# A change to a kernel

A Trainium2 kernel in Tile. Each change is traced through the code before it is run; then its result is given, and at the end why.

## The inputs

From the reference program:

~~~python
D_MODEL = 1024
BATCH = 1
SEQ = 128
DEPTH = 2
DEC_BATCH = 1
DEC_SEQ = 256
PAST_LEN = 128
F32 = jnp.float32
GRID_W = 64
N_EVEN = (DEPTH + 1) // 2
N_ODD = DEPTH // 2
HEAD_DIM = 64
ROPE_BASE = 10000.0
Q_BLOCK = 128
MASK_VALUE = -1e30
F_FLOOR = 1e-30
A_HEADS = 8
A_KV = 2
WINDOW = 128
B_HEADS = 4
B_DK = 128
B_DV = 128
B_CHUNK = 16
C_HEADS = 8
C_Q_LORA = 384
C_KV_LORA = 256
C_NOPE = 64
C_ROPE = 32
C_V = 64
D_HEADS = 8
D_KV = 4
MIX = A_HEADS * HEAD_DIM + B_HEADS * B_DV
D_FF = -(-8 * D_MODEL // (3 * 256)) * 256
EVEN_SIZES = (A_HEADS * HEAD_DIM, A_KV * HEAD_DIM, A_KV * HEAD_DIM,
              B_HEADS * B_DK, B_HEADS * B_DV, B_HEADS * B_DK, B_HEADS * B_DK, B_HEADS * B_DV)
ODD_SIZES = (C_Q_LORA, C_KV_LORA, C_ROPE, D_HEADS * HEAD_DIM, D_KV * HEAD_DIM, D_KV * HEAD_DIM)
EVEN_SPLIT = tuple(int(i) for i in np.cumsum(EVEN_SIZES)[:-1])
ODD_SPLIT = tuple(int(i) for i in np.cumsum(ODD_SIZES)[:-1])
EVEN_IN = int(sum(EVEN_SIZES))
~~~

The reference program's inputs, by name, type and shape:

~~~text
x_prompt: float32 [1, 128, 1024]
x_sample: float32 [1, 256, 1024]
cache_a_k: float32 [1, 1, 128, 2, 64]
cache_a_v: float32 [1, 1, 128, 2, 64]
state_b: float32 [1, 1, 2, 4, 128, 128]
cache_c_kv: float32 [1, 1, 128, 256]
cache_c_pe: float32 [1, 1, 128, 32]
cache_d_k: float32 [1, 1, 128, 4, 64]
cache_d_v: float32 [1, 1, 128, 4, 64]
c: float32 [1, 1024]
c_ctx: float32 [1024]
w_ada: float32 [2, 1024, 6144]
b_ada: float32 [2, 6144]
ln_g: float32 [2, 2, 1024]
ln_b: float32 [2, 2, 1024]
w_in_ab: float32 [1, 1024, 3328]
a_sink: float32 [1, 8]
b_lb: float32 [1, 2, 512]
b_gnorm: float32 [1, 128]
w_in_cd: float32 [1, 1024, 1696]
c_q_norm: float32 [1, 384]
c_kv_norm: float32 [1, 256]
c_w_q_up: float32 [1, 384, 768]
c_w_kv_up: float32 [1, 256, 1024]
d_q_norm: float32 [1, 64]
d_k_norm: float32 [1, 64]
w_out: float32 [2, 1024, 1024]
w_ffn_gate: float32 [2, 1024, 2816]
w_ffn_up: float32 [2, 1024, 2816]
w_ffn_down: float32 [2, 2816, 1024]
~~~

## The kernel

This version passes the check below. Parts that the changes do not touch are left out, as marked.

~~~python
from contextlib import ExitStack, contextmanager
import numpy as np
import concourse.bass as bass
import concourse.tile as tile
from concourse import mybir
from concourse._compat import with_exitstack
F32 = mybir.dt.float32
F32R = mybir.dt.float32r
U8 = mybir.dt.uint8
AF = mybir.ActivationFunctionType
ALU = mybir.AluOpType
AX = mybir.AxisListType
PSUM = bass.MemoryType.PSUM
DRAM = bass.MemoryType.DRAM
ET = mybir.EngineType
ORDERED = {ET.PE, ET.Activation, ET.DVE, ET.Pool}
P = 128
D = 1024
KD = 8
NTOK = 384
DFF = 2816
# ... lines 22 to 30 stand in the diff
ORDER = ((0, 1, 2, 3, 4, 5, 6, 7), (4, 5, 6, 7, 0, 1, 2, 3))
@with_exitstack
def tile_backbone_step(ctx, tc, I, O):
    nc = tc.nc
    (y_prompt, y_sample, o_ak, o_av, o_state, o_ckv, o_cpe, o_dk, o_dv) = O
    const = ctx.enter_context(tc.tile_pool(name="const", bufs=1))
    wraw = ctx.enter_context(tc.tile_pool(name="wraw", bufs=3))
    whl = ctx.enter_context(tc.tile_pool(name="whl", bufs=3))
    adap = ctx.enter_context(tc.tile_pool(name="adap", bufs=2))
    adas = ctx.enter_context(tc.tile_pool(name="adas", bufs=1))
    psa = ctx.enter_context(tc.tile_pool(name="psa", bufs=1, space=PSUM))
    dram = ctx.enter_context(tc.tile_pool(name="dram", bufs=1, space=DRAM))
    psum = {}
    def pst(name):
        return psum["ps"].tile([P, 512], F32, tag="ps", name=name)
    def pjt(name):
        return psum["pj"].tile([P, 512], F32, tag="pj", name=name)
    def lvt(name):
        return psum["lv"].tile([P, 512], F32, tag="lv", name=name)
    def pat(name):
        return psa.tile([P, 512], F32, tag="psa", name=name)
    def open_psum(n_ps, n_pj=0, n_lv=0):
        es = ExitStack()
        for k, n in (("lv", n_lv), ("ps", n_ps), ("pj", n_pj)):
            if n:
                psum[k] = es.enter_context(tc.tile_pool(name=k, bufs=n, space=PSUM))
        return es
    dma = nc.sync.dma_start
    @contextmanager
    def ahead(part, more=0):
        with tc.high_priority(offset=AHEAD[part] + more):
            yield
    ident = const.tile([P, P], F32, name="ident")
    nc.scalar.dma_start(out=ident, in_=I["k_ident"])
    cond = adas.tile([P, 256], F32, tag="row", name="cond")[0:16, 0:P]
    nc.scalar.dma_start(out=cond[0:8, :], in_=I["c_ctx"].rearrange("(k p) -> k p", p=P))
    nc.scalar.dma_start(out=cond[8:16, :], in_=I["c"].rearrange("a (k p) -> (a k) p", p=P))
    nc.scalar.activation(cond, cond, AF.Silu)
    p0 = psa.tile([P, 512], F32, tag="psa", name="p_cond")
    nc.tensor.transpose(p0[:, 0:16], cond, ident[0:16, 0:16])
    cT = const.tile([P, KD, 16, 2], F32, name="cT")
    nc.vector.tensor_copy(
        out=cT, in_=p0[:, 0:16].rearrange("p (c k) -> p k c", c=2).unsqueeze(2).to_broadcast([P, KD, 16, 2]))
# ... lines 74 to 81 left out
    xd = dram.tile([3, P, D], F32, name="xd")
# ... lines 83 to 86 left out
    def wload(src, kk, n, pool=None, tag="w", part="w"):
        with ahead(part):
            raw = wraw.tile([P, kk, n], F32, tag="wr", name="wr")
# ... lines 90 to 107 left out
    def load_consts():
# ... lines 109 to 115 left out
        for name, sh in (("rope", [P, 2, 2, 64]), ("ropec", [P, 2, 2, 32])):
# ... lines 117 to 154 left out
    def ada_bias(l, c):
        bias = adas.tile([P, 256], F32, tag="bias", name="ada_b")
        src = I["b_ada"][l:l + 1, c * D:(c + 1) * D].rearrange("a (h g n) -> a g h n", h=2, g=4)
# ... lines 158 to 183 left out
    def ada_chunk(l, c):
        acc = ada_acc()
        bias = ada_bias(l, c)
        for k in range(KD):
            raw = adap.tile([P, 2, 512], F32, tag="ar", name="ar")
            dma(out=raw, in_=I["w_ada"][l, k * P:(k + 1) * P, c * D:(c + 1) * D].rearrange("p (h n) -> p h n", h=2))
            ada_mm(acc, cTv[:, k, :], raw, k == 0, k == KD - 1)
        ada_end(l, c, acc, bias)
    def ada_steps(l, c, on_pe, pool, later):
        bias = ada_bias(l, c)
        acc = None
        if on_pe:
            acc = ada_acc()
            for k in range(KD):
                raw = adap.tile([P, 2, 512], F32, tag="ar", name="ar")
                dma(out=raw, in_=I["w_ada"][l, k * P:(k + 1) * P, c * D:(c + 1) * D].rearrange("p (h n) -> p h n", h=2))
# ... lines 200 to 203 left out
        for h in range(2):
            part = [pool.tile([P, 1, 512], F32, tag="part", bufs=3, name="part") for i in range(2)]
            for k in range(0, KD, 2):
                raw = adap.tile([P, 2, 512], F32, tag="ar", name="ar")
                dma(out=raw, in_=I["w_ada"][l, k * P:(k + 2) * P, c * D + h * 512:c * D + (h + 1) * 512].rearrange(
                    "(k p) n -> p k n", p=P))
                for j, i in ((0, 0), (0, 1), (1, 0), (1, 1)):
                    with ahead("adav1" if later else "adav"):
                        sc, dst = cT[:, k + j, 0, i:i + 1], part[i][:, 0]
                        if k + j == 0:
                            nc.vector.tensor_scalar(out=dst, in0=raw[:, j], scalar1=sc, scalar2=None, op0=ALU.mult)
                        else:
                            nc.vector.scalar_tensor_tensor(out=dst, in0=raw[:, j], scalar=sc, in1=dst,
# ... lines 217 to 230 left out
    def mod_scalars(l, s):
        gp = const.tile([P, KD, 2], F32, name=f"gp{l}{s}")
        bp = const.tile([P, KD, 2], F32, name=f"bp{l}{s}")
        sc = modT[l][:, 3 * s + 1].rearrange("p g j c -> p (g j) c")
        sh = modT[l][:, 3 * s].rearrange("p g j c -> p (g j) c")
        if (l, s) == (0, 0):
            return sc, sh
        i = 2 * l + s - 1
        lnT = C["lnT"]
        nc.vector.tensor_tensor(out=gp, in0=sc, in1=lnT[:, 0, i].unsqueeze(2).to_broadcast([P, KD, 2]), op=ALU.mult)
        nc.vector.tensor_tensor(out=bp, in0=sc, in1=lnT[:, 1, i].unsqueeze(2).to_broadcast([P, KD, 2]), op=ALU.mult)
        nc.vector.tensor_tensor(out=bp, in0=bp, in1=sh, op=ALU.add)
        return gp, bp
    def ada_first(u, raws, bias):
        ws = []
        for kq in range(4):
            raw = raws().rearrange("p (k a n) -> p k a n", k=2, a=2)
            src = I["w_ada"][0, kq * 256:(kq + 1) * 256, 0:2 * D].rearrange("(k p) (a n) -> p k a n", p=P, a=2)
# ... lines 249 to 268 left out
    def to_fm(pool, xn, t, gp, bp, light):
        cnd = min(t, 1)
        h32, hs, ls = [], [], []
        for hf, bank in ((0, pjt if t == 0 else pst), (1, pst)):
            ptv = bank("tp").rearrange("p (j n) -> p j n", j=4)
# ... lines 274 to 279 left out
            for j in range(4):
                k = 4 * hf + j
                sc, sh = gp[:, k, cnd:cnd + 1], bp[:, k, cnd:cnd + 1]
                if not light and hf == 1:
                    nc.vector.tensor_scalar(out=h32[hf][:, j, :], in0=ptv[:, j, :], scalar1=sc, scalar2=sh,
                                            op0=ALU.mult, op1=ALU.add)
                else:
                    nc.scalar.activation(h32[hf][:, j, :], ptv[:, j, :], AF.Identity, bias=sh, scale=sc)
# ... lines 288 to 298 left out
    def proj_parts(src, n, bank=None):
# ... lines 300 to 302 left out
        def part(t, u):
            if t not in acc:
                acc[t] = (bank or pjt)(f"pj{t}")
# ... lines 306 to 311 left out
    def proj_all(w, c0, n, bank=None):
        acc, part, load = proj_parts(lambda ks: w[ks, c0:c0 + n], n, bank)
        for u in range(4):
            load(u)
            for t in range(3):
                part(t, u)
        return acc
    def proj_tm(w, c0, n, evac):
        acc = proj_all(w, c0, n)
        for t in range(3):
            evac(t, acc[t])
    def proj_fm(w, c0, evac, bank=None, *mid):
        acc = [(bank or pjt)(f"pf{j}") for j in range(2)]
# ... lines 325 to 368 left out
    def out_second(w, order, i, pool, tag, part):
        return wload(w[order[i] * P:(order[i] + 2) * P, 512:D], 2, 512, pool, tag, part)
    def boundary(b1, x_t, l, s, lhsH, lhsL, order, w, nxt, xsrc, last, first=None, tail2=None, nxt_part=None):
        nk = len(order)
        TAIL = 4
        with ExitStack() as es:
            nbw = 6 if first and first[1] is None else 4
            bw = [es.enter_context(tc.tile_pool(name=f"bndw{i}", bufs=1)) for i in range(nbw)]
            b2 = es.enter_context(tc.tile_pool(name="bnd2", bufs=2))
            gb = b1.tile([P, 2, D], F32, tag="gb", name="gb")
            gd = gate_d[l, s].rearrange("i h g n -> i (h g n)")
            h0, h1 = slice(0, 512), slice(512, D)
            parts = [[h0, h1], [h0, h1], [h0, slice(512, 768), slice(768, D)]]
            acc = [[None] * len(p) for p in parts]
            ws = {}
            def step(t, i, q):
# ... lines 385 to 388 left out
                if acc[t][q] is None:
                    acc[t][q] = pjt("o") if q == 0 else (tail2 if tail2 and q == 2 else pst)("o")
                mm3(acc[t][q][:, 0:cs.stop - cs.start], lhsH(k)[:, tok(t)], lhsL(k)[:, tok(t)],
                    hi[:, cs.start - c0:cs.stop - c0], lo[:, cs.start - c0:cs.stop - c0], i == 0, i == nk - 1)
            def load(i, *a):
                k = order[i]
                hi, lo = wload(w[k * P:(k + 1) * P, :], 1, D, *a)
                ws[i, 0] = hi[:, 0], lo[:, 0], 0
            def rest():
                for c in range(2):
                    dma(out=gb[:, c, :], in_=gd[c:c + 1, :].to_broadcast([P, D]))
# ... lines 400 to 441 left out
            def norm(t):
                r = x_t[t]
                with ahead("chain"):
# ... lines 445 to 458 left out
            if last:
                lnb = [adap.tile([P, 2, 512], F32, tag="ar", name="lnb").rearrange("p k n -> p (k n)") for _ in range(2)]
                dma(out=lnb[0], in_=I["ln_g"][l, s:s + 1, :].to_broadcast([P, D]))
                dma(out=lnb[1], in_=I["ln_b"][l, s:s + 1, :].to_broadcast([P, D]))
                with tc.manual_schedule(engines=ORDERED):
                    def fin(f, t, *a):
# ... lines 465 to 469 left out
                    fin(finish_pool, 0, 0, 512)
                    fin(finish_pool, 0, 512, 768)
# ... lines 472 to 474 left out
                    fin(finish_pool, 0, 768, D)
                    fin(finish_pool, 1, 0, 256)
# ... lines 477 to 479 left out
                    fin(finish_pool, 1, 256, 512)
                    fin(finish_pool, 1, 512, 768)
                    f = [fin(finish_dve, *a) for a in ((1, 768, D), (2, 0, 512), (2, 512, D))]
                    for i in (1, 2, 1, 2, 0, 0):
                        next(f[i], None)
            else:
                part, pload = nxt_part
                with tc.manual_schedule(engines=ORDERED):
# ... lines 488 to 513 left out
                    lnb = b1.tile([P, 2, D], F32, tag="gb", name="lnb")
                    dma(out=lnb[:, 0, :], in_=I["ln_g"][l, s:s + 1, :].to_broadcast([P, D]))
                    dma(out=lnb[:, 1, :], in_=I["ln_b"][l, s:s + 1, :].to_broadcast([P, D]))
                    for t in range(3):
                        finish_x(t, x_t[t], (lnb[:, 0, :], lnb[:, 1, :]), s == 1)
    def neg_max(A, nm, mx, heads, col):
        if A.sink:
            nc.vector.scalar_tensor_tensor(out=nm, in0=mx, scalar=-A.scale, in1=C["nsink"][:, heads], op0=ALU.mult,
                                           op1=ALU.min)
        elif A.nh > 1:
            nc.vector.tensor_tensor(out=nm, in0=mx, in1=A.nsc[:, heads, col], op=ALU.mult)
        else:
            nc.vector.tensor_scalar(out=nm, in0=mx, scalar1=A.nsc[:, 0, col:col + 1], scalar2=None, op0=ALU.mult)
    def score_scale(A, h, col):
        return A.scale if A.sink else A.sc[:, h % A.nh, col:col + 1]
    def inv_sums(M, A, sm, nm, sink, n):
        if A.sink:
            es = M.sm.tile([P, n], F32, tag=f"es{n}", name="es")
            nc.vector.tensor_tensor(out=es.rearrange("p (a b) -> p a b", a=2), in0=nm, in1=sink, op=ALU.add)
            nc.scalar.activation(es, es, AF.Exp)
            nc.vector.tensor_tensor(out=sm, in0=sm, in1=es, op=ALU.add)
# ... lines 535 to 537 left out
    def pair_1(M, i, A):
        pr = [M.tile("pr", F32).rearrange("p (t k) -> p t k", t=2) for _ in range(2)]
# ... lines 540 to 543 left out
        for qt in range(2):
            s_ = [pst("s")[:, :NTOK] for _ in range(2)]
            A.s(s_, i, qt)
            for a in range(2):
                nc.vector.tensor_reduce(out=mx[:, qt, a:a + 1], in_=s_[a], op=ALU.max, axis=AX.X)
            neg_max(A, nm[:, qt], mx[:, qt], heads, 1 + qt)
            for a in range(2):
                nc.scalar.activation(pr[a][:, qt, :], s_[a], AF.Exp, bias=nm[:, qt, a:a + 1],
                                     scale=score_scale(A, 2 * i + a, 1 + qt),
                                     accum_out=sm[:, 2 * qt + a:2 * qt + a + 1])
        sink = C["sink"][:, heads].unsqueeze(1).to_broadcast([P, 2, 2]) if A.sink else None
        rd = inv_sums(M, A, sm, nm, sink, 4)
        for qt in range(2):
            for a in range(2):
                nc.gpsimd.tensor_scalar(out=pr[a][:, qt, :], in0=pr[a][:, qt, :],
                                        scalar1=rd[:, 2 * qt + a:2 * qt + a + 1], scalar2=1.0, op0=ALU.mult, op1=ALU.mult)
        return pr
# ... lines 561 to 569 left out
    def pair_2(M, i, A, pr):
        pt = {}
        for g, parts in enumerate((((0, 0), (0, 1)), ((1, 0), (1, 1)), ((0, 2), (1, 2)))):
            tp = pst("pt").rearrange("p (b q) -> p b q", b=2)
            to = M.tile("pt", F32).rearrange("p (b q) -> p b q", b=2)
            for b, (a, kc) in enumerate(parts):
                for qt in range(2):
                    nc.tensor.transpose(tp[:, b, qt * P:(qt + 1) * P], pr[a][:, qt, kc * P:(kc + 1) * P], ident)
                pt[a, kc] = to[:, b, :]
            evac((g + i) % 2, to, tp)
        ov = A.bank("ov")[:, 0:256]
        for kc in range(3):
            for a in range(2):
                nc.tensor.matmul(ov[64 * a:64 * a + 64], A.v(kc + 1, 2 * i + a), pt[a, kc], start=(kc == 0),
                                 stop=(kc == 2))
        put(ov.unsqueeze(1), A.c0 + i, 1, slice(P, NTOK))
    def prompt_1(M, _, A):
        s_ = [pst("s").rearrange("p (h k) -> p h k", h=4) for _ in range(2)]
        A.sp(s_)
        pr = [M.tile("pr", F32)[:, 0:512].rearrange("p (h k) -> p h k", h=4) for _ in range(2)]
        mx = M.sm.tile([P, 2, 4], F32, tag="mx8", name="mx")
        sm = M.sm.tile([P, 8], F32, tag="sm8", name="sm")
        nm = M.sm.tile([P, 2, 4], F32, tag="nm8", name="nm")
        for a in range(2):
            nc.vector.tensor_reduce(out=mx[:, a], in_=s_[a], op=ALU.max, axis=AX.X)
            neg_max(A, nm[:, a], mx[:, a], slice(a, 8, 2), 0)
            for i in range(4):
                nc.scalar.activation(pr[a][:, i, :], s_[a][:, i, :], AF.Exp, bias=nm[:, a, i:i + 1],
                                     scale=score_scale(A, 2 * i + a, 0), accum_out=sm[:, 4 * a + i:4 * a + i + 1])
        sink = C["sink"].rearrange("p (i a) -> p a i", a=2) if A.sink else None
        rd = inv_sums(M, A, sm, nm, sink, 8)
        for a in range(2):
            nc.gpsimd.tensor_tensor(out=pr[a], in0=pr[a], in1=rd[:, 4 * a:4 * a + 4].unsqueeze(2).to_broadcast([P, 4, P]),
                                    op=ALU.mult)
        return pr
    def prompt_2(M, _, A, pr):
        pt = []
        for a in range(2):
            tp = pst("pt").rearrange("p (h q) -> p h q", h=4)
            for i in range(4):
                nc.tensor.transpose(tp[:, i, :], pr[a][:, i, :], ident)
            pt.append(M.tile("pt", F32).rearrange("p (h q) -> p h q", h=4))
            evac(a, pt[a], tp)
        ov = A.bank("ov").rearrange("p (h q) -> p h q", h=4)
        for i in range(4):
            for a in range(2):
                nc.tensor.matmul(ov[64 * a:64 * a + 64, i, :], A.v(0, 2 * i + a), pt[a][:, i, :], start=True, stop=True)
        put(ov, A.c0, 4, slice(0, P))
    def pair_scores(outs, q, k, stop):
        for a in range(2):
            rows = slice(64 * a, 64 * a + 64)
            nc.tensor.matmul(outs[a], q[rows], k[rows], start=True, stop=stop)
    def attention(M, A):
        work = [(prompt_1, prompt_2, 0)] + [(pair_1, pair_2, i) for i in range(4)]
        prev = None
        for f1, f2, h in work:
            pr = f1(M, h, A)
            if prev:
                prev[0](M, prev[1], A, prev[2])
            prev = (f2, h, pr)
            yield
        prev[0](M, prev[1], A, prev[2])
        yield
    def drain(*gens):
        gens = list(gens)
        while gens:
            for g in list(gens):
                if next(g, 1):
                    gens.remove(g)
    def rope_apply(M, x, nh, hd, tab, tt, dst, dup, tag="t2"):
        q = hd // 4
        t2f = M.tile(tag, F32)[:, 0:nh * hd].rearrange("p (h d) -> p h d", h=nh)
        xv = x.rearrange("p h (b k q) -> p h b k q", b=2, k=2)
        t2 = t2f.rearrange("p h (b k q) -> p h b k q", b=2, k=2)
        sv = tab[:, tt, 1, :].rearrange("p (b k q) -> p b k q", b=2, k=2)
        for k in range(2):
            nc.gpsimd.tensor_tensor(out=t2[:, :, :, k, :], in0=xv[:, :, :, 1 - k, :],
                                    in1=sv[:, :, k, :].unsqueeze(1).to_broadcast([P, nh, 2, q]), op=ALU.mult)
        nc.vector.tensor_tensor(out=x, in0=x, in1=tab[:, tt, 0, :].unsqueeze(1).to_broadcast([P, nh, hd]), op=ALU.mult)
        if dup:
            for d, sl in dst:
                n = sl.stop - sl.start
                nc.vector.tensor_tensor(out=d, in0=x[:, sl].unsqueeze(2).to_broadcast([P, n, 2, hd]),
                                        in1=t2f[:, sl].unsqueeze(2).to_broadcast([P, n, 2, hd]), op=ALU.add)
        else:
            nc.vector.tensor_tensor(out=dst, in0=x, in1=t2f, op=ALU.add)
    def dups(M, nh):
        r = []
        for h0 in range(0, nh, 4):
            n = min(4, nh - h0)
            r.append((M.tile("t2", F32)[:, 0:n * P].rearrange("p (h a d) -> p h a d", h=n, a=2), slice(h0, h0 + n)))
        return r
    def dup_or_rope(M, t, x, nh, tab):
        ds = dups(M, nh)
        if t:
            rope_apply(M, x, nh, 64, tab, t - 1, ds, True)
            return ds
        for d, sl in ds:
            nc.scalar.activation(d, x[:, sl].unsqueeze(2).to_broadcast([P, sl.stop - sl.start, 2, 64]), AF.Copy)
        return ds
    def turn_q(x, qT, tk):
        tp = pst("tq").rearrange("p (i t) -> p i t", i=4)
        for i in range(4):
            nc.tensor.transpose(tp[:, i, :], x[:, 2 * i:2 * i + 2, :].rearrange("p a d -> p (a d)"), ident)
        nc.scalar.activation(qT[:, :, tk], tp, AF.Copy)
    def turn_k(ds, kT, tk, bank=pst):
        for d, sl in ds:
            n = sl.stop - sl.start
            tp = bank("tk").rearrange("p (h t) -> p h t", h=4)
# ... lines 679 to 682 left out
    class Att:
        def __init__(self, s, sp, v, c0, scale=None, sink=False, sc=None, nsc=None, nh=1, bank=pst):
            self.bank = bank
            self.s, self.sp, self.v, self.c0, self.scale, self.sink = s, sp, v, c0, scale, sink
            self.sc, self.nsc, self.nh = sc, nsc, nh
    class Slots:
        def __init__(self, es, spec):
            self.pools = {}
            for tag, (n, w) in spec.items():
                self.pools[tag] = (es.enter_context(tc.tile_pool(name="m_" + tag, bufs=n)), w)
            self.sm = es.enter_context(tc.tile_pool(name="smm", bufs=2))
            self.one = self.pools["one"][0]
        def tile(self, tag, dt):
            p, w = self.pools[tag]
            return p.tile([P, w], dt, tag=tag, name=tag)
    def mixer_ab():
# ... lines 699 to 701 left out
        es = ExitStack()
        M = Slots(es, {"one": (1, 0), "pr": (4, 768), "pt": (6, 512), "qS": (2, 1536), "f": (1, 1536),
                       "X": (4, 1664), "at": (2, 768), "vB": (2, 768), "kq": (3, 768), "t2": (5, 512),
# ... lines 705 to 722 left out
        def ev_f(pr, d, X, f):
            def ev(j, acc):
                c = slice(4 * d + 2 * pr + j, 4 * d + 2 * pr + j + 1)
# ... lines 726 to 734 left out
        def hg_proj(pr):
            q, X, f = hg_tiles("qS")
            proj_fm(w, 768 + 256 * pr, ev_q(q))
            proj_fm(w, 1792 + 256 * pr, ev_f(pr, 0, X, f))
            proj_fm(w, 2304 + 256 * pr, ev_f(pr, 1, X, f))
# ... lines 740 to 744 left out
            AT = M.tile("at", F32).rearrange("p (b t) -> p b t", b=6)
# ... lines 746 to 788 left out
        def hg_out(pr, X, AT, eb, vB):
# ... lines 790 to 792 left out
            S0 = M.tile("t2", F32).rearrange("p (j d v) -> p j d v", j=2, d=2)
            S1 = M.tile("t2", F32).rearrange("p (j d v) -> p j d v", j=2, d=2)
            for d in range(2):
                dma(out=S0[:, :, d, :], in_=I["state_b"][0, 0, d, 2 * pr:2 * pr + 2].rearrange("h k v -> k h v"))
            so = M.tile("t2", F32).rearrange("p (j d v) -> p j d v", j=2, d=2)
            for j in range(2):
# ... lines 799 to 801 left out
                kt = M.tile("t2", F32).rearrange("p (i d) -> p i d", i=4)
# ... lines 803 to 811 left out
            for d in range(2):
                dma(out=o_state[0, 0, d, 2 * pr:2 * pr + 2].rearrange("h k v -> k h v"), in_=so[:, :, d, :])
# ... lines 814 to 832 left out
            def gate(gB):
                for t in range(3):
# ... lines 835 to 838 left out
                    sl = (slice(None), slice(4 + 2 * pr, 6 + 2 * pr), slice(t * P, (t + 1) * P))
# ... lines 840 to 843 left out
        def raws():
            turn[0] += 1
            i = turn[0] % 5
            if i > 2:
                return adap.tile([P, D], F32, tag="ar", name="ar0")
            return M.one.tile([P, D], F32, tag=f"kv{i}", name="ar1")
        xh = {}
        xq = [M.tile("qS", F32).rearrange("p (u j n) -> p u j n", u=2, j=2) for _ in range(2)]
        xT = [xq[u // 2][:, u % 2] for u in range(4)]
        def x_load(u):
            xh[u] = M.tile("pr", F32).rearrange("p (t n) -> p t n", t=3)
# ... lines 855 to 857 left out
        def x_turn(k0, k1):
            for k in range(k0, k1):
                tp = pst("xtp")
# ... lines 861 to 868 left out
        def h_part(u):
            for j in range(2):
                k = 2 * u + j
                h32 = M.sm.tile([P, NTOK], F32, tag="sg", name="h32")
                for cnd, sl in ((0, slice(0, P)), (1, slice(P, NTOK))):
                    sc, sh = modT[0][:, 1, u, j, cnd:cnd + 1], modT[0][:, 0, u, j, cnd:cnd + 1]
                    C["h1"] = nc.scalar.activation(hH[:, k, sl], xT[u][:, j, sl], AF.Identity, bias=sh, scale=sc)
                    nc.vector.tensor_scalar(out=h32[:, sl], in0=xT[u][:, j, sl], scalar1=sc, scalar2=sh,
                                            op0=ALU.mult, op1=ALU.add)
                C["h0"] = nc.vector.tensor_tensor(out=hL[:, k, :], in0=h32, in1=hH[:, k, :].bitcast(F32), op=ALU.subtract)
        w0 = {}
        def proj_load(u):
            ks = slice(u * 256, (u + 1) * 256)
            w0[u] = (wload(w[ks, 768:1024], 2, 256, part="w0"),
                     wload((w[ks, 1792:2048], w[ks, 2304:2560]), 2, 512, part="w0"))
        def proj_part(u, i, js):
            hi, lo = w0[u][min(i, 1)]
            for j in js:
                if u == 0:
                    acc0[i, j] = (pjt if i < 2 and (i, j) != (1, 1) else pst)("a0")
# ... lines 889 to 896 left out
        for g in range(4):
            src = I["b_ada"][0:1, (g // 2) * D:(g // 2 + 1) * D].rearrange("a (u j n) -> a u j n", u=4, j=2)
            nc.scalar.dma_start(out=bias[32 * g:32 * g + 32], in_=src[:, :, g % 2, :].to_broadcast([32, 4, P]))
        with tc.manual_schedule(engines={ET.SP, ET.PE}):
# ... lines 901 to 926 left out
            stg = lambda sh, dt, n: M.tile("t2", dt)[:, 0:sh[1] * sh[2]].rearrange("p (a b) -> p a b", a=sh[1])
            load_masks(stg, M.one)
# ... lines 929 to 935 left out
        qT = M.tile("qS", F32).rearrange("p (i t) -> p i t", i=4)
        kT = M.one.tile([P, 2, 512], F32, tag="kv0", name="kT")
        vA = M.one.tile([P, 4, 2, 64], F32, tag="kv2", name="vA")
        def a_ctx():
            kcx = dups(M, 2)
            for i in range(2):
                dma(out=kcx[0][0][:, :, i, :], in_=I["cache_a_k"][0, 0])
            dma(out=vA[:, 3], in_=I["cache_a_v"][0, 0])
            turn_k(kcx, [kT], slice(384, 512))
        def evac_q(t, acc):
            x = M.tile("t2", F32).rearrange("p (h d) -> p h d", h=8)
            nc.scalar.activation(x, acc.rearrange("p (h d) -> p h d", h=8), AF.Copy)
            if t:
                rope_apply(M, x, 8, 64, C["rope"], t - 1, x, False)
            turn_q(x, qT, tok(t))
        def evac_kv(t, acc):
            kv = M.sm.tile([P, 2, 64], F32, tag="kv", name="kv")
            src = acc[:, :256].rearrange("p (h d) -> p h d", h=4)
            nc.scalar.activation(kv, src[:, 0:2], AF.Copy)
            nc.scalar.activation(vA[:, t], src[:, 2:4], AF.Copy)
            if t == 0:
                dma(out=o_ak[0, 0], in_=kv)
                dma(out=o_av[0, 0], in_=vA[:, 0])
            turn_k(dup_or_rope(M, t, kv, 2, C["rope"]), [kT], tok(t))
        def s_sample(outs, i, qt):
            pair_scores(outs, qT[:, i, P + qt * P:P + (qt + 1) * P], kT[:, i // 2, P:512], False)
            cs = slice(P, 2 * P) if qt == 0 else slice(0, P)
            for o in outs:
                nc.tensor.matmul(o[:, cs], C["identR"], C["bmask"][:, qt, :], start=False, stop=True)
        def s_prompt(outs):
            for i in range(4):
                pair_scores([o[:, i, :] for o in outs], qT[:, i, 0:P], kT[:, i // 2, 0:P], True)
        vB = [None, None]
        def ev_v(t, acc):
            for pr in range(2):
                if t == 0:
                    vB[pr] = M.tile("vB", F32).rearrange("p (t j v) -> p t j v", t=3, j=2)
                nc.scalar.activation(vB[pr][:, t], acc[:, 256 * pr:256 * pr + 256].rearrange("p (j v) -> p j v", j=2),
                                     AF.Copy)
        def ev_g(t, acc):
            sg = M.tile("t2", F32)
            nc.scalar.activation(sg, acc, AF.Sigmoid)
            nc.vector.tensor_tensor(out=sg, in0=sg, in1=acc, op=ALU.mult)
            for pr in range(2):
                nc.gpsimd.tensor_tensor(out=gB[:, pr, t],
# ... lines 981 to 994 stand in the diff
            proj_tm(w, 2816, 512, ev_g)
        with ahead("attA"):
            drain(attention(M, Att(s_sample, s_prompt, lambda tl, h: vA[:, tl, h // 4, :], 0, SC_A, True)))
        with ahead("ho0"):
            hg_out(0, st0[1], *lv0, vB[0])(gB[:, 0])
        with ahead("of0"):
            first = out_first(I["w_out"][0], ORDER[0])
        with ahead("ho1"):
            hg_out(1, st1[1], *lv1, vB[1])(gB[:, 1])
        es.close()
        return ps1, first
    def ffn_parts(l):
        return proj_parts(lambda ks: (I["w_ffn_gate"][l, ks, 0:256], I["w_ffn_up"][l, ks, 0:256]), 512)
    def ffn(l, acc0, ps):
        wg, wu = I["w_ffn_gate"][l], I["w_ffn_up"][l]
        with tc.tile_pool(name="fft", bufs=3) as ft:
            def glu(i, ts, g, u, n):
                sg = ft.tile([P, NTOK], F32, tag="sg", name="sg")
                nc.scalar.activation(sg[:, :n], g, AF.Silu)
                a32 = ft.tile([P, NTOK], F32, tag="a32", name="a32")
                nc.vector.tensor_tensor(out=a32[:, :n], in0=sg[:, :n], in1=u, op=ALU.mult)
                if i is not None:
                    split(aH[i][:, ts], aL[i][:, ts], a32[:, :n], nc.vector)
                return a32
            def first():
                for t in range(3):
                    a32 = glu(None, None, acc0[t][:, 0:256], acc0[t][:, 256:512], 256)
                    tp = pjt("ta").rearrange("p (j n) -> p j n", j=4)
                    for j in range(2):
                        nc.tensor.transpose(tp[:, j, :], a32[:, j * P:(j + 1) * P], ident)
                    for j in range(2):
                        nc.scalar.activation(aH[j][:, tok(t)], tp[:, j, :], AF.Copy)
                    for j in range(2):
                        nc.vector.tensor_tensor(out=aL[j][:, tok(t)], in0=tp[:, j, :], in1=aH[j][:, tok(t)].bitcast(F32),
                                                op=ALU.subtract)
            for u in range(1, 11):
                acc = []
                def keep(j, a):
                    acc.append(a)
                n = OPT[f"a{l}"] if l == 0 or u > 1 else (0, 0, 0, 0)
                proj_fm(wg, u * 256, keep, pst, *([first] if u == 1 else []), lambda: ada_some(n[0]))
                ada_some(n[1])
                proj_fm(wu, u * 256, keep, None, lambda: ada_some(n[2]))
                ada_some(n[3])
                for j in range(2):
                    glu(2 * u + j, slice(0, NTOK), acc[j], acc[2 + j], NTOK)
                if u == 1 and l == 0:
                    ps.close()
                    ps = open_psum(4, 3)
            ada_some(100)
        return ps
    def fold_rope(g, new):
        tb = const.tile([P, 2, 2, 64], F32, name="tb") if new else C["rope"]
        src = C["rope"]
        q4 = lambda a: a.rearrange("p (b k q) -> p b k q", b=2, k=2)
        for tt in range(2):
            nc.vector.tensor_tensor(out=tb[:, tt, 0, :], in0=src[:, tt, 0, :], in1=C[g], op=ALU.mult)
            for k in range(2):
                nc.vector.tensor_tensor(out=q4(tb[:, tt, 1, :])[:, :, k, :], in0=q4(src[:, tt, 1, :])[:, :, k, :],
                                        in1=q4(C[g])[:, :, 1 - k, :], op=ALU.mult)
        return tb
    def rms_scale(pool, ss, n, inv):
        nc.vector.tensor_scalar(out=ss[:, :n], in0=ss[:, :n], scalar1=inv, scalar2=1e-6, op0=ALU.mult, op1=ALU.add)
        rd = pool.tile([P, 8], F32, tag="rds", name="rds")
        rsqrt(rd[:, :n], ss[:, :n], n)
        return rd
    def cd_parts():
        return proj_parts(lambda ks: I["w_in_cd"][0][ks, 1184:1696], 512)
    def mixer_cd(ps1, acc0):
        w = I["w_in_cd"][0]
# ... lines 1065 to 1071 stand in the diff
        for name, nh in (("C", 1), ("D", 8)):
            scl[name] = [M.pools["sc"][0].tile([P, nh, 3], F32, name=a + name) for a in ("sc", "nsc")]
        ada_later(1)
        def query_scale(name, t, ss, inv, scale):
            sc, nsc = scl[name]
            nh = sc.shape[1]
            rd = rms_scale(M.sm, ss, nh, inv)
            nc.vector.tensor_scalar(out=sc[:, :, t], in0=rd[:, :nh], scalar1=scale, scalar2=None, op0=ALU.mult)
            nc.vector.tensor_scalar(out=nsc[:, :, t], in0=rd[:, :nh], scalar1=-scale, scalar2=None, op0=ALU.mult)
        def t8(dt, name):
            return M.tile("m8", dt).rearrange("p (a n) -> p a n", a=4)
        def d_ctx():
            kcx = dups(M, 4)
            for i in range(2):
                dma(out=kcx[0][0][:, :, i, :], in_=I["cache_d_k"][0, 0])
            dma(out=vD[:, 3], in_=I["cache_d_v"][0, 0])
            turn_k(kcx, kD, slice(384, 512), pjt)
        def head_ss(acc, nh):
            sq = M.tile("t2", F32)[:, 0:nh * 64].rearrange("p (h d) -> p h d", h=nh)
            nc.scalar.activation(sq, acc.rearrange("p (h d) -> p h d", h=nh), AF.Square)
            ss = M.sm.tile([P, 8], F32, tag="ssd", name="ssd")
            nc.vector.tensor_reduce(out=ss[:, :nh], in_=sq, op=ALU.add, axis=AX.X)
            return ss
        def evac_dkv(t, acc):
            kk = acc[:, 0:256]
            vv = acc[:, 256:512].rearrange("p (h d) -> p h d", h=4)
            rd = rms_scale(M.sm, head_ss(kk, 4), 4, 1.0 / 64)
            nc.scalar.activation(vD[:, t], vv, AF.Copy)
            if t == 0:
                dma(out=o_dv[0, 0], in_=vD[:, 0])
            kn = M.tile("t2", F32)[:, 0:256].rearrange("p (h d) -> p h d", h=4)
            nc.vector.tensor_tensor(out=kn, in0=kk.rearrange("p (h d) -> p h d", h=4),
                                    in1=rd[:, 0:4].unsqueeze(2).to_broadcast([P, 4, 64]), op=ALU.mult)
            if t == 0:
                nc.vector.tensor_tensor(out=kn, in0=kn, in1=C["gdk"].unsqueeze(1).to_broadcast([P, 4, 64]),
                                        op=ALU.mult)
                dma(out=o_dk[0, 0], in_=kn)
            turn_k(dup_or_rope(M, t, kn, 4, tbk), kD, tok(t), pjt)
        def evac_dq(t, acc):
            qn = M.tile("t2", F32).rearrange("p (h d) -> p h d", h=8)
            nc.scalar.activation(qn, acc.rearrange("p (h d) -> p h d", h=8), AF.Copy)
            ss = head_ss(acc, 8)
            if t:
                rope_apply(M, qn, 8, 64, tbq, t - 1, qn, False)
            else:
                nc.vector.tensor_tensor(out=qn, in0=qn, in1=C["gdq"].unsqueeze(1).to_broadcast([P, 8, 64]), op=ALU.mult)
            turn_q(qn, qD, tok(t))
            with ahead("qs"):
                query_scale("D", t, ss, 1.0 / 64, SC_D)
        def sd_sample(outs, i, qt):
            pair_scores(outs, qD[:, i, P + qt * P:P + (qt + 1) * P], kD[i // 2][:, i % 2, P:512], True)
        def sd_prompt(outs):
            for i in range(4):
                pair_scores([o[:, i, :] for o in outs], qD[:, i, 0:P], kD[i // 2][:, i % 2, 0:P], True)
        def lat_t(t, lat, pe):
            tp = pjt("tl").rearrange("p (j t) -> p j t", j=4)
            for j in range(2):
                nc.tensor.transpose(tp[:, j, :], lat[:, j * P:(j + 1) * P], ident)
# ... lines 1130 to 1136 left out
        def c_ctx_():
            lcx = M.tile("u2", F32)[:, 0:288]
# ... lines 1139 to 1141 left out
        def evac_ckv(t, acc):
            ss = M.sm.tile([P, 8], F32, tag="ssc", name="ssc")
            lat = M.tile("u2", F32)
            nc.scalar.activation(lat[:, 0:256], acc[:, 0:256], AF.Square, accum_out=ss[:, 0:1])
# ... lines 1146 to 1148 left out
            nc.vector.scalar_tensor_tensor(out=lat[:, 0:256], in0=acc[:, 0:256], scalar=rd[:, 0:1], in1=C["gckv"],
                                           op0=ALU.mult, op1=ALU.mult)
            if t == 0:
                dma(out=o_ckv[0, 0], in_=lat[:, 0:256])
                dma(out=o_cpe[0, 0], in_=pe[:, 0, :])
                lat_t(0, lat[:, 0:256], pe[:, 0, :])
            else:
                rope_apply(M, pe[:, 0:1, :], 1, 32, C["ropec"], t - 1, pe[:, 1:2, :], False, "u2")
                lat_t(t, lat[:, 0:256], pe[:, 1, :])
        def evac_cq(t, acc):
            ss = M.sm.tile([P, 8], F32, tag="ssc", name="ssc")
            cq = M.tile("u2", F32)
            c32 = M.tile("u2", F32)[:, 0:384].rearrange("p (j t) -> p j t", j=3)
            nc.scalar.activation(cq[:, 0:384], acc[:, :384], AF.Copy)
# ... lines 1163 to 1165 left out
            for j in range(3):
                nc.tensor.transpose(tp[:, j, :], cq[:, j * P:(j + 1) * P], ident)
# ... lines 1168 to 1171 left out
        def kv_up():
            kvr = [wraw.tile([P, 1024], F32, tag="wr", name="wr") for _ in range(2)]
# ... lines 1174 to 1181 left out
            vC = t8(F32, "vC")
            for t in range(4):
                vp = pjt("vn")
                for k in range(2):
                    mm3(vp, latH[:, k, tok(t)], latL[:, k, tok(t)], kvh[k][:, 1], kvl[k][:, 1], k == 0, k == 1)
                evac(t % 2, vC[:, t], vp)
            for j in range(4):
                kp = pjt("kn")
                for k in range(2):
                    mm3(kp, kvh[k][:, 0, j * P:(j + 1) * P], kvl[k][:, 0, j * P:(j + 1) * P],
                        latH[:, k, :], latL[:, k, :], k == 0, k == 1)
                o = kT[j // 2]
                nc.scalar.activation(o[0:64, 2 * (j % 2), :], kp[0:64, :], AF.Copy)
                nc.vector.tensor_copy(out=o[0:64, 2 * (j % 2) + 1, :], in_=kp[64:128, :])
            return vC
        def q_up():
            for nh in range(2):
                qa = [pjt(f"qu{t}") for t in range(3)]
                for k in range(3):
                    hi, lo = wload(I["c_w_q_up"][0, k * P:(k + 1) * P, nh * 384:(nh + 1) * 384], 1, 384)
                    for t in range(3):
                        mm3(qa[t][:, :384], cqH[:, k, tok(t)], cqL[:, k, tok(t)], hi[:, 0], lo[:, 0], k == 0, k == 2)
                for t in range(3):
                    q = M.tile("u2", F32)[:, 0:384].rearrange("p (h d) -> p h d", h=4)
                    nc.scalar.activation(q, qa[t][:, :384].rearrange("p (h d) -> p h d", h=4), AF.Copy)
                    if t:
                        rope_apply(M, q[:, :, 64:96], 4, 32, C["ropec"], t - 1, q[:, :, 64:96], False, "u2")
                    tp = pjt("tqc").rearrange("p (h t) -> p h t", h=4)
                    for h in range(4):
                        nc.tensor.transpose(tp[0:96, h, :], q[:, h, :], ident)
                    nc.vector.tensor_copy(out=qT[nh][0:96, :, tok(t)], in_=tp[0:96])
        def sc_sample(outs, i, qt):
            for a in range(2):
                h = 2 * i + a
                nc.tensor.matmul(outs[a], qT[h // 4][0:96, h % 4, P + qt * P:P + (qt + 1) * P],
                                 kT[h // 4][0:96, h % 4, P:512], start=True, stop=True)
        def sc_prompt(outs):
            for h in range(8):
                nc.tensor.matmul(outs[h % 2][:, h // 2, :], qT[h // 4][0:96, h % 4, 0:P], kT[h // 4][0:96, h % 4, 0:P],
                                 start=True, stop=True)
        qD = M.tile("qS", F32).rearrange("p (i t) -> p i t", i=4)
        kD = [keep.tile([P, 2, 512], F32, tag="k4", name="k4") for _ in range(2)]
# ... lines 1224 to 1250 stand in the diff
        es.close()
        return ps1, first
    def ada_later(l):
        todo = ADA[l][0]
        for i, a in enumerate(todo):
            with ahead("ada", AHEAD["ada_step"] * i):
                ada_chunk(*a)
    x_in = [I["x_prompt"][0], I["x_sample"][0, 0:P], I["x_sample"][0, P:2 * P]]
    x_mid = [xd[t] for t in range(3)]
    keep = None
    for l in range(2):
        if l == 0:
            ps, first = mixer_ab()
        else:
            keep = ctx.enter_context(tc.tile_pool(name="keep", bufs=4))
            ps, first = mixer_cd(ps, acc)
        ms = mod_scalars(l, 1)
        with tc.tile_pool(name="bnd", bufs=1) as b1:
            x_t = [b1.tile([P, D], F32, name=f"x{t}") for t in range(3)]
            acc, *part = ffn_parts(l)
            boundary(b1, x_t, l, 0, lambda k: hH[:, k, :], lambda k: hL[:, k, :], ORDER[l], I["w_out"][l], lambda: ms,
                     x_in if l == 0 else x_mid, False, first, lvt if l == 0 else None, part)
            with tc.tile_pool(name="part", bufs=1) as pp, tc.tile_pool(name="ffn", bufs=1) as fp:
                kept = [keep.tile([P, 2, 512], F32R, tag="k4", name="k4") for _ in range(4)] if keep else []
                n = 22 - len(kept)
                aH, aL = [[fp.tile([P, NTOK], F32R, name=f"{a}{i}") for i in range(n - 1, -1, -1)][::-1] +
                          [x[:, i, 0:NTOK] for x in kept] for i, a in enumerate(("aH", "aL"))]
                if l == 0:
                    with ahead("rope"), tc.issue_after(C["h0"].ins):
                        tbk, tbq = fold_rope("gdk", True), fold_rope("gdq", False)
                ada_todo.extend(ada_steps(*a, pp, l) for a in ADA[l][1])
                ps = ffn(l, acc, ps)
                ms2 = mod_scalars(1, 0) if l == 0 else None
                acc, *part = cd_parts() if l == 0 else (None, None)
                boundary(b1, x_t, l, 1, lambda k: aH[k], lambda k: aL[k], list(range(22)), I["w_ffn_down"][l],
                         lambda: ms2, None, l == 1, nxt_part=part)
    ps.close()
def _tables():
    n = np.arange(256)
    row = (n // GRID_W).astype(np.float32)
    col = (n % GRID_W).astype(np.float32)
    def tab(hd):
        q = hd // 4
        inv = (np.float32(10000.0) ** (-np.arange(q, dtype=np.float32) / np.float32(q))).astype(np.float32)
        ar = (row[:, None] * inv).astype(np.float32)
# ... lines 1296 to 1312 left out
def kernel(**inputs):
# ... lines 1314 to 1321 left out
    outs = [nc.dram_tensor(f"out_{i}", s, F32, kind="ExternalOutput").ap() for i, s in enumerate(_OUTS)]
# ... lines 1323 to 1326 left out
~~~

## The check

Each version is built for the chip and then run in the instruction-level simulator with its race detector on. The run must end, and the outputs must be finite and agree with the reference within bounds. A version can fail by a data race, a semaphore race, a deadlock, NaN or inf, wrong values, a read of memory that it has not written, or a refusal by the build. The simulator fills memory that was never written with NaN and refuses most reads of bytes that still belong to an earlier tile. Tile gives a tile its slot at its first write; tiles of one tag take their slots in the order in which the code first writes them, while other ready work may be reordered; a deadlock over slots is found when the kernel is built.

## Change 1, to the kernel above

~~~diff
--- before.py
+++ after.py
@@ -22,9 +22,9 @@
 ALPHA = 4 ** 0.25
 GRID_W = 64
 NEG = -1e30
-AHEAD = {"w": 1500, "w0": -700, "lv0": 1000, "lv1": 800, "attA": 1500, "attC": 400, "attD": 100, "fin": 500, "qs": -1500,
+AHEAD = {"w": 1500, "w0": -700, "lv0": 1000, "lv1": 800, "attA": 1500, "attC": 400, "attD": 400, "fin": 500, "qs": -1500,
          "ada": -400, "ada_step": -500, "of0": -500, "of1": 1500, "ho0": 300, "ho1": 300, "gb": 100, "ib": -60,
-         "kvup": 30, "cq": -200, "dctx": -100, "lat": -400, "chain": -700, "qup": 1000, "rope": 1000, "adav": -500,
+         "kvup": 30, "cq": 0, "dctx": -100, "lat": 0, "chain": -700, "qup": 300, "rope": 1000, "adav": -500,
          "of2": -200, "adav1": -100}
 ADA = (([(0, 2), (0, 3), (0, 4)], [(0, 5, 0), (1, 0, 1), (1, 1, 0), (1, 2, 1), (1, 3, 0), (1, 4, 1)]), ([], [(1, 5, 0)]))
 OPT = {"e0": 4, "e1": 5, "a0": (2, 1, 1, 1), "a1": (1, 0, 1, 0)}
@@ -981,14 +981,14 @@
                                         in0=sg[:, 256 * pr:256 * pr + 256].rearrange("p (j v) -> p j v", j=2),
                                         in1=C["gnorm"].unsqueeze(1).to_broadcast([P, 2, P]), op=ALU.mult)
         lv0, lv1 = [], []
+        a_ctx()
+        proj_tm(w, 512, 256, evac_kv)
+        proj_tm(w, 0, 512, evac_q)
         st1 = hg_proj(1)
         with ahead("lv0"):
             drain(hg_levels(*st0, lv0))
         with ahead("lv1"):
             drain(hg_levels(*st1, lv1))
-        a_ctx()
-        proj_tm(w, 512, 256, evac_kv)
-        proj_tm(w, 0, 512, evac_q)
         with ahead("ib"):
             proj_tm(w, 1280, 512, ev_v)
         with ahead("gb"):
@@ -1065,7 +1065,7 @@
         SC_D = 64 ** -0.5
         SC_C = 96 ** -0.5
         es = ExitStack()
-        M = Slots(es, {"m4": (4, 1152), "u2": (3, 512), "t2": (5, 512), "one": (1, 0), "m8": (3, 2048), "qS": (2, 1536),
+        M = Slots(es, {"m4": (4, 1152), "u2": (3, 512), "t2": (5, 512), "one": (1, 0), "m8": (3, 2048), "qS": (3, 1536),
                        "pr": (4, 768), "pt": (6, 512), "sc": (1, 0)})
         vD = M.one.tile([P, 4, 4, 64], F32, name="vD")
         scl = {}
@@ -1224,27 +1224,26 @@
         kT = [t8(F32, f"kT{i}") for i in range(2)]
         latH, latL = [M.tile("m4", F32R)[:, 0:1024].rearrange("p (k n) -> p k n", k=2) for _ in range(2)]
         cqH, cqL = [M.tile("m4", F32R).rearrange("p (k n) -> p k n", k=3) for _ in range(2)]
-        acc1 = proj_all(w, 672, 512, pst)
         for t in range(3):
             evac_dkv(t, acc0[t])
-        d_ctx()
-        for t in range(3):
-            evac_dq(t, acc1[t])
         with ahead("cq"):
             proj_tm(w, 0, 384, evac_cq)
         with ahead("lat"):
             c_ctx_()
             proj_tm(w, 384, 288, evac_ckv)
+        acc1 = proj_all(w, 672, 512, pst)
+        d_ctx()
+        for t in range(3):
+            evac_dq(t, acc1[t])
         with ahead("kvup"):
             vC = kv_up()
-        with ahead("attD"):
-            drain(attention(M, Att(sd_sample, sd_prompt, lambda tl, h: vD[:, tl, h // 2, :], 4,
-                                   sc=scl["D"][0], nsc=scl["D"][1], nh=8, bank=pat)))
         qT = [M.tile("qS", F32).rearrange("p (h t) -> p h t", h=4) for _ in range(2)]
         with ahead("qup"):
             q_up()
-        with ahead("attC"):
-            drain(attention(M, Att(sc_sample, sc_prompt, lambda tl, h: vC[:, tl, h * 64:(h + 1) * 64], 0,
+        with ahead("attD"):
+            drain(attention(M, Att(sd_sample, sd_prompt, lambda tl, h: vD[:, tl, h // 2, :], 4,
+                                   sc=scl["D"][0], nsc=scl["D"][1], nh=8, bank=pat)),
+                  attention(M, Att(sc_sample, sc_prompt, lambda tl, h: vC[:, tl, h * 64:(h + 1) * 64], 0,
                                    sc=scl["C"][0], nsc=scl["C"][1], bank=pat)))
         with ahead("of1"):
             first = out_first(I["w_out"][1], ORDER[1], keep)
~~~

### Trace

1. The diff, hunk by hunk.
 - `AHEAD`: attD 100→400, cq −200→0, lat −400→0, qup 1000→300. Scheduling priorities only.
 - `mixer_ab`: `a_ctx()` and the kv and q projections move before `hg_proj(1)` and both `hg_levels`. Touches `qS` (2 slots), `t2` (5), `kv0`, `kv2`, `pj`, `ps`.
 - `mixer_cd` slots: `qS` 2→3, 1536 floats each, so 6144 more bytes per partition.
 - `mixer_cd` body: `acc1` and `evac_dq` move after cq and lat; `qT` and `q_up` move before attention; the D and C attentions go into a single `drain`. Touches `pr` (4), `pt` (6), `ps`, `psa`, `m8`, `qS`.

2. Priorities. The offsets change which ready work goes first. They do not change the order of first writes within a tag, so this hunk alone adds no hazard.

3. Move in `mixer_ab`. Who writes `qT` and `kT` before the attention reads them? `a_ctx`, `evac_kv` and `evac_q` still stand above `with ahead("attA")`. With two `qS` slots, the first-write order of `qT` and the `qS` tile of `hg_proj(1)` is now swapped. If a tile of st0 holds the other slot, the `qS` tile of st1 waits for `hg_levels(*st0, lv0)`, written later. The banks of `hg_levels` and the making of `st0` are left out, so this stays open.

4. `qS` in `mixer_cd`. The tiles are `qD`, `qT[0]`, `qT[1]`: three. `q_up` now writes both `qT` before attention D reads `qD`; three slots hold all three, so no slot wait arises there. `m8` needs `kT[0]`, `kT[1]`, `vC`: three of three. `m4` needs `latH`, `latL`, `cqH`, `cqL`: four of four. The space total cannot be formed.

5. Moved reads in `mixer_cd`. `kD` is written by `evac_dkv` and `d_ctx`, `qD` and `scl["D"]` by `evac_dq`, `vC` and `kT` by `kv_up`, `qT` by `q_up`. `evac_cq` stands above `q_up`. All precede the joint `drain` in the code, and Tile tracks each dependency. `acc1` takes three `ps` banks and `turn_q` a fourth, which is free.

6. How many `ps` banks exist here? After `u == 1 and l == 0`, `ps = open_psum(4, 3)`: 4 `ps`, 3 `pj`, and `psa` has 1, making 8, the whole of PSUM. The replaced regions of `mixer_cd` open no further pool. So `pst` has 4 slots.

7. The joint drain, run by hand. `for g in list(gens): if next(g, 1)` alternates, since `yield` gives None.
 - Round 1, D: `prompt_1` makes `pr` tiles 1, 2 and yields. C: `prompt_1` makes `pr` tiles 3, 4 and yields. All four `pr` slots are full; each generator holds its pair in `prev`.
 - Round 2, D: `pr = f1(M, h, A)` runs `pair_1` with i=0 first, and only then `prev[0](M, prev[1], A, prev[2])`, which is `prompt_2` on tiles 1, 2.
 So `pr` tiles 5, 6 are first written in `pair_1` while tiles 1, 2 still await their readers.

8. Can `prompt_2` be scheduled ahead and free tiles 1, 2? Its transposes read `pr[a][:, i, :]`, ready after the Pool multiply, and write `tp = pst("pt")`. That is a `ps` tile, and it comes in first-write order behind the four `pst("s")` tiles of `pair_1` (two for qt=0, two for qt=1). These are distinct from the `s` tiles of the prompts, which are released once their exponentials finish.

9. Slots of `ps` at that point. The four `s` tiles of `pair_1` take all four slots. `pt` is the fifth and needs the first `s` released. Its last reader is `nc.scalar.activation(pr[a][:, qt, :], s_[a], AF.Exp, ...)`, whose output is `pr` tile 5. Tile 5 needs the slot of tile 1, which is released only after the transposes of `prompt_2` into `pt`. The circle is: exp → `pr` slot → `prompt_2` transposes → `ps` slot → exp. No other release helps: tiles 3, 4 of C are read by C's `prompt_2`, later still, whose `pt` stands behind the same queue.

10. Why did separate drains escape this? With a single generator, the prompt holds tiles 1, 2, pair 0 takes the free 3, 4, its exponentials run, the `s` banks empty, and `prompt_2` gets its bank. Pair 1 then takes slots 1, 2. Four `pr` tiles are exactly enough for one attention and two short for two.

11. Remaining places. `A.bank("ov")` is the single `psa` slot, used in code order by both; evacuation by `put` does not need a later tile. The out projection after the drain is unchanged.

12. Weighing. Step 9 is a cycle over slots that no priority breaks, since both tags take slots in code order. It is met when the kernel is built. The `mixer_ab` question of step 3 is unproved, and would be of the same kind. The forecast is a deadlock.

Verdict before the run: it deadlocks (chance of passing: 4 in 100).

### Result

The version deadlocked.

~~~text
DeadlockException: Deadlock detected!
Tile ar_8118 (needed by I-8119, InstDMACopy from kernel.py::208) is waiting for a slot of tag 'ar' (without tag= or offset=, a tile's tag is its name) of pool 'adap' (bufs=2); all of that tag's slots are held by ar_7970, ar_8038.
Tile wh_7260 (needed by I-7262, InstActivation from kernel.py::97) is waiting for a slot of tag 'k4' of pool 'keep' (bufs=4); all of that tag's slots are held by k4_5795, k4_5796, wh_7254, wl_7255.
Tile lnb_7692 (needed by I-7693, InstDMACopy from kernel.py::515) is waiting for a slot of tag 'gb' of pool 'bnd' (bufs=1); all of that tag's slots are held by gb_7300.
Tile pr_6679 (needed by I-6691, InstActivation from kernel.py::551) is waiting for a slot of tag 'pr' (without tag= or offset=, a tile's tag is its name) of pool 'm_pr' (bufs=4); all of that tag's slots are held by pr_6627, pr_6628, pr_6658, pr_6659.
Tile pt_6708 (needed by I-6709, InstMatmult from kernel.py::610) is waiting for a slot of tag 'ps' of pool 'ps' (bufs=4); all of that tag's slots are held by s_6684, s_6685, s_6693, s_6694.
Tile wr_7350 (needed by I-7351, InstDMACopy from kernel.py::93) is waiting for a slot of tag 'wr' (without tag= or offset=, a tile's tag is its name) of pool 'wraw' (bufs=3); all of that tag's slots are held by wr_7258, wr_7338, wr_7344.
If the tiles on a line above must be live at the same time, raise bufs= for their tag or give some of them another tag.
  line 1322, in kernel: with tile.TileContext(nc, schedule_with_timeline_sim=True) as tc:
~~~

## Trying a fix

Steps 7 to 9 found it: pr_6679 of `pair_1` waits behind pr_6627, pr_6628, pr_6658, pr_6659, while pt_6708 waits behind s_6684, s_6685, s_6693, s_6694. The joint `drain` must carry one pending pair, not one per attention; a shared `prev` does so within four slots.

~~~diff
--- before.py
+++ after.py
@@ -620,14 +620,15 @@
             rows = slice(64 * a, 64 * a + 64)
             nc.tensor.matmul(outs[a], q[rows], k[rows], start=True, stop=stop)
-    def attention(M, A):
+    def attention(M, *atts):
         work = [(prompt_1, prompt_2, 0)] + [(pair_1, pair_2, i) for i in range(4)]
         prev = None
         for f1, f2, h in work:
-            pr = f1(M, h, A)
-            if prev:
-                prev[0](M, prev[1], A, prev[2])
-            prev = (f2, h, pr)
-            yield
-        prev[0](M, prev[1], A, prev[2])
+            for A in atts:
+                pr = f1(M, h, A)
+                if prev:
+                    prev[0](M, *prev[1:])
+                prev = (f2, h, A, pr)
+                yield
+        prev[0](M, *prev[1:])
         yield
     def drain(*gens):
@@ -1243,6 +1244,6 @@
         with ahead("attD"):
             drain(attention(M, Att(sd_sample, sd_prompt, lambda tl, h: vD[:, tl, h // 2, :], 4,
-                                   sc=scl["D"][0], nsc=scl["D"][1], nh=8, bank=pat)),
-                  attention(M, Att(sc_sample, sc_prompt, lambda tl, h: vC[:, tl, h * 64:(h + 1) * 64], 0,
+                                   sc=scl["D"][0], nsc=scl["D"][1], nh=8, bank=pat),
+                            Att(sc_sample, sc_prompt, lambda tl, h: vC[:, tl, h * 64:(h + 1) * 64], 0,
                                    sc=scl["C"][0], nsc=scl["C"][1], bank=pat)))
         with ahead("of1"):
~~~

D and C still alternate, but `prompt_2` of D now follows `prompt_1` of C and precedes `pair_1` of D. At most two pending and two new `pr` tiles are live, four of four, and one of the four `s` tiles is released before the next `pt`. The single attention of `mixer_ab` keeps its order. No pool grows. The other message lines look like followers of the circle; the remaining risk is the space of the third `qS` slot, or a later slot circle. Chance of passing: 80 in 100.

The patched version passed the check.

The run confirms that one pending pair suffices in four `pr` slots; the patched version was not run on a chip. The patch cures the fault and keeps D and C interleaved; it gives up a separate pending pair per attention. "must carry one pending pair" is too strong: by count, six `pr` slots would hold two, though no run tried that. The hunks were not tested apart.

## Why change 1 failed

The rule that decides the case stands with the check: tiles of one tag are first written in code order, and a circle of slot waits is found when the kernel is built. A priority cannot lift a later tile past that order. Before change 1, each attention was drained to its end before the next began, so a single pair was pending whenever `pair_1` ran.

On a chip. The build stops while the instructions are being ordered, so no program exists and nothing reaches a chip.

The trace in hindsight. Steps 7 to 9 decided it, and the message bears them out. Step 6 is false in words where it says "open no further pool". The replaced `Slots` line opens ten, one for each of nine tags and `smm`; none is in PSUM, so its 8 banks stand. Step 5 is incomplete on `kT`: the printed lines of `kv_up` write only its partitions 0 to 63, while `sc_sample` and `sc_prompt` read 0 to 95; the writer of the rest is not printed. Step 10's "two short for two" holds for two generators with a `prev` each; the patched version serves both attentions with four.

Step 3 rested on left-out lines about `hg_levels`; the patched version keeps that order and passes, so the doubt is settled for the check, as is the space total that step 4 left open. Step 11 guessed at `put`, whose lines are left out; the patched version also keeps the single `psa` slot.

To carry over. When software-pipelined generators that share slot pools are interleaved, count the tiles each holds across its `yield` plus the next stage's new tiles. Then check whether the consumer that frees them needs a slot, of that tag or another, queued behind the stalled producer.
